# A change to a kernel

A Trainium2 kernel in raw Bass. Each change is traced through the code before it is run; then its result is given, and at the end why.

## The inputs

From the reference program:

~~~python
D_MODEL = 1024
BATCH = 1
SEQ = 256
DEPTH = 2
MLA_HEADS = 16
MLA_Q_RANK = 384
MLA_KV_RANK = 256
MLA_NOPE = 64
MLA_ROPE = 32
MLA_QK = MLA_NOPE + MLA_ROPE
MLA_V = 64
ROPE_THETA = 10000.0
Q_BLOCK = 128
GLA_HEADS = 4
GLA_DK = D_MODEL // 2 // GLA_HEADS
GLA_DV = D_MODEL // GLA_HEADS
GLA_GATE_RANK = 16
GLA_TAU = 16.0
GLA_CHUNK = 64
PEER_HEADS = 8
PEER_NKEYS = 128
PEER_EXPERTS = PEER_NKEYS * PEER_NKEYS
PEER_QDIM = 128
PEER_HALF = PEER_QDIM // 2
PEER_TOPK = 16
PEER_BLOCK = 128
NORM_EPS = 1e-6
N_MLA = (DEPTH + 1) // 2
N_GLA = DEPTH // 2
DEPTH_2 = 1
CHUNK = 64
D_CONV = 1024
CONV_WIDTH = 3
HEAD_DIM = 64
N_HEADS = 16
D_ATT = N_HEADS * HEAD_DIM
N_GROUPS = 4
EXPERTS_PER_GROUP = 8
N_EXPERTS = N_GROUPS * EXPERTS_PER_GROUP
TOP_K = 2
D_EXPERT = 512
MOE_BLOCK = 256
EPS = 1e-6
SPLITS = (D_CONV, D_CONV, D_CONV, D_ATT, D_ATT, D_ATT, N_HEADS, D_MODEL, D_MODEL)
D_IN_PROJ = sum(SPLITS)
_drawn_inputs = setup_inputs
def setup_inputs(seed=0):
    out = dict(first_inputs(seed))
    for name, value in second_inputs(seed + 1).items():
        if name != "x":
            out[name + "_2"] = value
    return out
def setup_inputs(seed=0):
    import zlib
    import numpy as np
    out = dict(_drawn_inputs(seed))
    spreads = {}
    factors = {'gla_b_g': 3.02, 'conv_b_2': 4.092, 'norm_final_g_2': 2.881}
    for name, (base, spread) in spreads.items():
        noise = np.random.default_rng([zlib.crc32(name.encode()), seed]).standard_normal(out[name].shape)
        drawn = base * np.exp(spread * noise) if base else spread * noise
        out[name] = __import__('jax').numpy.asarray(drawn.astype(out[name].dtype))
    for name, factor in factors.items():
        out[name] = (out[name] * factor).astype(out[name].dtype)
    return out
~~~

## The kernel

This version passes the check below. Parts that the changes do not touch are left out, as marked.

~~~python
import numpy as np
import concourse.bass as bass
from concourse import mybir
from contextlib import ExitStack
P = 128
S, D = 256, 1024
NT = S // P
KD = D // P
BANK = 512
EPS = 1e-6
NEG = -1e30
QR, KVR, ROPE, NOPE, DV = 384, 256, 32, 64, 64
H, QK = 16, NOPE + ROPE
HALF = ROPE // 2
GH, GDK, GDV, GR, CH = 4, 128, 256, 16, 64
TAU = 16.0
PH, PK, NKEYS = 8, 16, 128
NEXP = NKEYS * NKEYS
FH, FD = 16, 64
NG, EPG, NE, F = 4, 8, 32, 512
SLOTS = 64
ROUNDS = S // SLOTS
PAIRS = NE // 2
NW = 3
RU, RV = 8, 8
DIAGS, LEAD = 6, 2
BLK, LAG = 8, 12
AHEAD = LAG
NU = 4 * P
NB = 6
BEFORE = [("mla", 0), ("route", 0)]
BESIDE = [[("mla", 1), ("route", 1)], [("gla", 0), ("route", 2)], [("gla", 1), ("route", 3)], []]
AFTER = [("mix", 0), ("moe", 0)]
STAGES = BEFORE + [key for beside in BESIDE for key in beside] + AFTER
def attention_jobs(t):
    jobs = [f"S{t}_0", f"S{t}_1"]
    for g in range(H // 2):
        jobs.append(f"T{t}_{g}")
        if g + 2 < H // 2:
            jobs.append(f"S{t}_{g + 2}")
        jobs.append(f"O{t}_{g}")
    return jobs
def turned_jobs(t):
    return [f"oT{t}_0", f"oT{t}_1"]
def stage_jobs(stage, v):
    if stage == "mla":
        return (["x0", "x1", "down0", "down1", "cq", "ckv", "q0", "q1", "q2", "kv0", "kv1", "kv2", "kv3"]
                + [f"qT{i}" for i in range(4)] + [f"kT{i}" for i in range(4)] + attention_jobs(v) + turned_jobs(v) + ["out0", "out1"])
    if stage == "route":
        return ["x0", "x1", "q0", "q1"] + [f"s{i}" for i in range(4)]
    if stage == "gla":
        return ["x0", "x1", "q", "k", "v0", "v1", "r0", "r1", "low", "gate", "kd", "at", "kv00", "kv01", "kv10",
                "kv11", "o0", "o1", "oT0", "oT1", "out0", "out1"]
    if stage == "mix":
        return (["x00", "x01", "x10", "x11"]
                + [f"{m}{i}" for m in ("cc", "cu", "cb", "q", "k") for i in range(4)]
                + ["v00", "v01", "v10", "v11", "f"] + [f"{m}{i}" for m in ("gc", "ga") for i in range(4)]
                + attention_jobs(0) + attention_jobs(1) + turned_jobs(0) + turned_jobs(1)
                + [f"yc{i}" for i in range(4)] + [f"ya{i}" for i in range(4)] + ["o00", "o01", "o10", "o11"])
    return ["x00", "x01", "x10", "x11", "r0", "r1", "rank"]
def attention_order(t):
    return [f"m{t}_{g}" for g in range(H // 2)]
def stage_steps(kind, stage, v):
    if kind == "dve":
        if stage == "mla":
            return ["xn", "cos_arg", "lat", "qk"] + attention_order(v) + [f"n{v}", "resid"]
        if stage == "route":
            return ["xn", "shift", "ready"]
        if stage == "gla":
            return ["xn", "abs", "b", "qd", "kd", "at", "state1", "on", "state2", "resid"]
        if stage == "mix":
            return (["xn0", "xn1", "abs", "cum"] + attention_order(0) + attention_order(1)
                    + ["n0", "n1", "convy", "m", "resid"])
        return ["xn0", "xn1", "gshift", "eshift", "picked", "keys"]
    if stage == "mla":
        return ["trig"] + [f"e{v}_{g}" for g in range(H // 2)]
    if stage == "route":
        return ["exp"]
    if stage == "gla":
        return ["exp", "ln", "eb", "ekd"]
    if stage == "mix":
        return ["exp", "ln"] + [f"e{t}_{g}" for t in range(2) for g in range(H // 2)]
    return ["gexp", "eexp"]
def number(lists):
    out, n = {}, 0
    for key in STAGES:
        for name in lists(*key):
            n += 1
            out[key + (name,)] = n
    return out
JOB = number(stage_jobs)
STEP = {kind: number(lambda s, v, kind=kind: stage_steps(kind, s, v)) for kind in ("dve", "act")}
def stage_rows(stage, v):
    if stage == "mla":
        return {"x1": 2, "down0": 4, "down1": 3, "cq": 2, "q0": 1, "q1": 1, "q2": 1, "kv0": 1, "kv1": 1, "kv2": 1,
                "kv3": 10, "qT1": 1, "qT3": 1, "kT1": 1,
                **{f"{m}{v}_{g}": 1 for g in range(H // 2) for m in "TO"}, "out0": 3, "out1": 4}
    if stage == "route":
        return {"x1": 2, "q0": 3, "q1": 2, "s0": 1, "s1": 14, "s3": END[v] - sum(stage_rows(*PARTNER[v]).values()) - 22}
    return {"x1": 2, "q": 3, "k": 3, "v0": 3, "v1": 3, "r0": 3, "r1": 3, "low": 1, "gate": 8, "kd": 1, "at": 1,
            "kv01": 1, "kv11": 3, "o1": 5, "oT1": 1, "out0": 3, "out1": 4}
PARTNER = {1: ("mla", 1), 2: ("gla", 0), 3: ("gla", 1)}
READY = 12
END = {1: P - READY, 2: P - READY - LAG - 1, 3: P - READY - LAG - 1}
def row_targets():
    out, n = [0] * len(JOB), 0
    for g, beside in enumerate(BESIDE):
        n = g * P + LAG + 1 if g else 0
        for key in beside:
            more = stage_rows(*key)
            for name in stage_jobs(*key):
                n += more.get(name, 0)
                out[JOB[key + (name,)] - 1] = n
    return out
ROW_TARGET = row_targets()
class Rows:
    def __init__(self, take):
        self.take, self.n = take, 0
    def one(self):
        self.take(self.n)
        self.n += 1
    def until(self, n):
        while self.n < n:
            self.one()
    def upto(self, job):
        self.until(ROW_TARGET[job - 1])
    def part(self, job, i, n):
        at = ROW_TARGET[job - 2]
        self.until(at + (ROW_TARGET[job - 1] - at) * i // n)
    def close(self, g):
        self.until((g + 1) * P + LAG + (1 if g < 3 else 0))
def stage_pieces(stage, v):
    def two(w, names, c0=0):
        return [(w, c0, BANK, names[0]), (w, c0 + BANK, BANK, names[1])]
    if stage == "mla":
        return ([("attn_gain0", 0, D, "x1"), ("w_down", 0, BANK, "down0"), ("w_down", BANK, QR + KVR + ROPE - BANK, "down1")]
                + [("w_uq", i * BANK, BANK, f"q{i}") for i in range(3)]
                + [("w_ukv", i * BANK, BANK, f"kv{i}") for i in range(4)]
                + two("mla_w_o", ["out0", "out1"]))
    if stage == "route":
        return [(f"ffn_gain{v // 2}", 0, D, "x1")] + two(f"w_query{v // 2}", ["q0", "q1"])
    if stage == "gla":
        return ([("attn_gain1", 0, D, "x1"), ("gla_w_in", 0, BANK, "q"), ("gla_w_in", BANK, BANK, "k")]
                + two("gla_w_in", ["v0", "v1"], 2 * BANK) + two("gla_w_in", ["r0", "r1"], 4 * BANK)
                + [("gla_w_in", 6 * BANK, GR, "low")] + two("gla_w_o", ["out0", "out1"]))
    if stage == "mix":
# ... lines 147 to 154 left out
PIECES = [(key, piece) for key in STAGES for piece in stage_pieces(*key)]
def build(nc, a, out):
    f32, i32, u32 = mybir.dt.float32, mybir.dt.int32, mybir.dt.uint32
    ALU, ACT, AX = mybir.AluOpType, mybir.ActivationFunctionType, mybir.AxisListType
    X = AX.X
    ctx = ExitStack()
    with ctx:
        def sb(name, shape, dt=f32):
            return ctx.enter_context(nc.sbuf_tensor(name, shape, dt))
        def sem(name):
            return ctx.enter_context(nc.semaphore(name))
# ... lines 166 to 170 left out
        before = sb("before", [P, P])
        chunk_causal = sb("chunk_causal", [P, CH])
        iota16 = sb("iota16", [P, PK])
        iota64 = sb("iota64", [P, SLOTS])
        inv_freq = sb("inv_freq", [P, HALF])
        pos_i = sb("pos_i", [P, NT], i32)
        lat_gain = sb("lat_gain", [P, QR + KVR])
        qn_gain = sb("qn_gain", [P, QK])
# ... lines 179 to 181 left out
        w_g2 = sb("w_g2", [GR, GH * GDK])
        sub_keys = sb("sub_keys", [P, 2, NKEYS])
        conv_w = sb("conv_w", [P, 3, KD])
        conv_b = sb("conv_b", [P, KD])
# ... lines 186 to 193 left out
        px = sb("px", [P, 2, D])
        idx = sb("idx", [P, 2, P], i32)
        gate = sb("gate", [P, 2, P])
        hid = sb("hid", [P, P])
# ... lines 198 to 200 left out
        psum = ctx.enter_context(nc.psum_tensor("psum", [P, 8, BANK], f32))
        def carve(region, at, *shape):
            n = int(np.prod(shape))
            v = region[:, at:at + n]
            if len(shape) == 2:
                v = v.rearrange("p (a b) -> p a b", a=shape[0])
            if len(shape) == 3:
                v = v.rearrange("p (a b c) -> p a b c", a=shape[0], b=shape[1])
            return v
        xn = carve(work, 0, D)
        xT = carve(work, 1024, KD, P)
        m_lat, m_cT = carve(work, 2048, QR + KVR + ROPE), carve(work, 2720, 5, P)
# ... lines 213 to 221 left out
        k_V = carve(kept, 4096, NT, D)
        r_S = carve(work, 2048, 2 * PH, NKEYS)
        r_t = carve(work, 2048, PH, PK * PK)
        r_c = carve(work, 4096, PH, PK * PK)
        r_qT = carve(work, 4096, PH, P)
        r_val = carve(work, 6144, 2 * PH, PK)
        r_idx = carve(work, 6400, 2 * PH, PK)
        r_idf = carve(work, 6656, 2 * PH, PK)
        r_best = carve(work, 6912, PH, PK)
        r_pos = carve(work, 7040, PH, PK)
        r_ab = carve(work, 7168, 2, P)
        r_sel = carve(work, 7424, 2, P)
# ... lines 234 to 286 left out
        dve_step = sem("dve_step")
# ... lines 288 to 313 left out
        NCONST = 8
        SMALL_LOADS = 14
        def heads_of(g):
            return [4 * (g // 2) + g % 2, 4 * (g // 2) + g % 2 + 2]
        def job_bank(key, name):
            return psum[:, (JOB[key + (name,)] - 1) % NB, :]
        def piece_source(what, c0, n):
# ... lines 321 to 326 left out
            w = {"w_down": a["mla_w_down"], "w_uq": a["mla_w_uq"], "w_ukv": a["mla_w_ukv"], "mla_w_o": a["mla_w_o"],
                 "gla_w_in": a["gla_w_in"], "gla_w_o": a["gla_w_o"], "w_in_2": a["w_in_2"],
                 "w_conv_out": a["w_conv_out_2"], "w_att_out": a["w_att_out_2"], "w_out": a["w_out_2"],
                 "w_router": a["w_router"]}.get(what)
            if w is None:
                w = a["peer_w_query"][int(what[-1])]
            return w[:, c0:c0 + n].rearrange("(k p) n -> p k n", p=P)
        def piece_view(n):
            _, (what, c0, cols, _) = PIECES[n]
            if "gain" in what:
                return ring[:, n % NW, 0:D]
            k = {"w_uq": QR // P, "w_ukv": KVR // P}.get(what, KD)
            return ring[:, n % NW, 0:k * cols].rearrange("p (k n) -> p k n", k=k)
        def e_slot(s):
            if s < NW:
                base = ring[:, s, :]
            else:
                base = rows[:, (s - NW) * KD * BANK:(s - NW + 1) * KD * BANK]
            if s % 3 == 2:
                return base.rearrange("p (k n) -> p k n", k=F // P)
            return base.rearrange("p (k n) -> p k n", k=KD)
        @block.sync
        def _(sp):
            for t in range(NT):
                sp.dma_start(h[:, t, :], a["x"][t * P:(t + 1) * P, :]).then_inc(loaded, 16)
            for dst, src in ((pos_i[:, :], a["positions"]),
# ... lines 353 to 363 left out
                sp.dma_start(dst, src).then_inc(loaded, 16)
            for n, (key, (what, c0, cols, last)) in enumerate(PIECES):
                if n >= NW:
                    old_key, old = PIECES[n - NW]
# ... lines 368 to 371 left out
            def load_pair(r, i, n):
                for m in range(3):
                    for e in range(2):
                        s = 3 * e + m
                        if r or i:
                            if m < 2:
                                sp.wait_ge(e_gu_filled, 2 * n + m - 1)
                            else:
                                sp.wait_ge(e_y_filled, 2 * n)
                        w = (a["w_e_gate_2"], a["w_e_up_2"], a["w_e_down_2"])[m]
                        src = w[bass.ds(2 * i + e, 1), :, :].rearrange("e (k p) n -> p (e k) n", p=P)
                        sp.dma_start(e_slot(s), src).then_inc(e_w[s], 16)
            for i in range(PAIRS):
                load_pair(0, i, i)
            sp.wait_ge(dve_step, STEP["dve"][("moe", 0, "keys")])
            most = sp.value_load(e_cnt_i[0:1, 0:1], min_val=0, max_val=S)
            for r in range(1, ROUNDS):
# ... lines 389 to 392 left out
            sp.dma_start(out.rearrange("(t p) d -> p t d", p=P), e_out).then_inc(stored, 16)
            sp.wait_ge(stored, 16)
        @block.gpsimd
        def _(pool):
            pool.memset(ident[:], 0.0)
            pool.memset(causal, 0.0)
            pool.memset(ones[:], 1.0)
            pool.memset(before[:], 1.0)
            pool.memset(chunk_causal[:], 1.0)
            for j in range(HALF):
                pool.memset(inv_freq[:, j:j + 1], float(np.float32(10000.0) ** np.float32(-j / HALF)))
            pool.iota(iota16[:], [[1, PK]], base=0, channel_multiplier=0, allow_small_or_imprecise_dtypes=True)
            pool.iota(iota64[:], [[1, SLOTS]], base=0, channel_multiplier=0, allow_small_or_imprecise_dtypes=True)
            pool.memset(zeros, 0.0).then_inc(const_ready, 1)
            pool.wait_ge(const_ready, 1)
            pool.affine_select(out=ident[:], in_=ident[:], compare_op=ALU.not_equal, fill=1.0, base=0,
                               pattern=[[-1, P]], channel_multiplier=1)
            pool.affine_select(out=causal, in_=causal, compare_op=ALU.is_ge, fill=-NEG, base=0,
                               pattern=[[-1, P]], channel_multiplier=1)
            pool.affine_select(out=before[:], in_=before[:], compare_op=ALU.is_gt, fill=0.0, base=0,
                               pattern=[[1, P]], channel_multiplier=-1)
            second = rows[:, 0:CH]
            pool.affine_select(out=chunk_causal[:], in_=chunk_causal[:], compare_op=ALU.is_ge, fill=0.0, base=0,
                               pattern=[[1, CH]], channel_multiplier=-1)
            pool.affine_select(out=second, in_=ones[:, 0:CH], compare_op=ALU.is_ge, fill=0.0, base=CH,
                               pattern=[[1, CH]], channel_multiplier=-1).then_inc(const_ready, 1)
            pool.wait_ge(const_ready, 2)
            pool.affine_select(out=second, in_=second, compare_op=ALU.is_ge, fill=0.0, base=-CH,
                               pattern=[[0, CH]], channel_multiplier=1).then_inc(const_ready, 1)
            pool.wait_ge(const_ready, 3)
            pool.tensor_tensor(chunk_causal[:], chunk_causal[:], second, ALU.add).then_inc(const_ready, 1)
            def fetch_u(n):
                g, r = n // P, n % P
                if r == 0:
                    pool.wait_ge(dve_step, STEP["dve"][("route", g, "ready")])
                if n >= RU:
                    pool.wait_ge(u_used, n - RU + 1)
                pool.indirect_dma_start(out=u_rows[:, n % RU, :], out_offset=None, in_=a["peer_u"][g // 2],
                                        in_offset=bass.IndirectOffsetOnAxis(ap=idx[:, g % 2, r:r + 1], axis=0)
                                        ).then_inc(u_here[n % RU], 16)
            def fetch_v(n):
                g, r = n // P, n % P
                if n >= RV:
                    pool.wait_ge(v_used, n - RV + 1)
                pool.indirect_dma_start(out=v_rows[:, n % RV, :], out_offset=None, in_=a["peer_v"][g // 2],
                                        in_offset=bass.IndirectOffsetOnAxis(ap=idx[:, g % 2, r:r + 1], axis=0)
                                        ).then_inc(v_here[n % RV], 16)
            for n in range(NU + AHEAD):
                if n < NU:
                    fetch_u(n)
                if n >= AHEAD:
                    fetch_v(n - AHEAD)
        @block.vector
        def _(dve):
            links = [0]
            def link(ins):
                links[0] += 1
                ins.then_inc(dve_link, 1)
                dve.wait_ge(dve_link, links[0])
            def V(name, key):
                dve.sem_inc(dve_step, 1)
                done_names.append(key + (name,))
            done_names = []
            V_ = nc.vector
            last_got = [0]
            def got(key, name):
                last_got[0] = JOB[key + (name,)]
                rows_done.upto(last_got[0] - 1)
                dve.wait_ge(emptied, last_got[0])
            def act_got(key, name, job):
                rows_done.upto(JOB[key + (job,)])
                dve.wait_ge(act_step, STEP["act"][key + (name,)])
            def part(i, n):
                rows_done.part(last_got[0], i, n)
            def rstd(col, n, count):
                s = small[:, col:col + n]
                link(V_.tensor_scalar(s, s, 1.0 / count, EPS, ALU.mult, ALU.add))
                y, half = small[:, 80:80 + n], small[:, 100:100 + n]
                link(V_.tensor_scalar(half.bitcast(i32), s.bitcast(i32), 1, None, ALU.logical_shift_right))
                link(V_.tensor_scalar(y.bitcast(i32), half.bitcast(i32), -1.0, float(0x5f3759df), ALU.mult, ALU.add))
                for _ in range(4):
                    link(V_.scalar_tensor_tensor(half, y, -0.5, y, ALU.mult, ALU.mult))
                    link(V_.tensor_tensor(half, half, s, ALU.mult))
                    link(V_.scalar_tensor_tensor(y, half, 1.5, y, ALU.add, ALU.mult))
                link(V_.tensor_copy(s, y))
            def norm(src, dst, gain):
                link(V_.tensor_tensor_reduce(out=dst, in0=src, in1=src, scale=1.0, scalar=0.0, op0=ALU.mult,
                                             op1=ALU.add, accum_out=small[:, 0:1]))
                rstd(0, 1, D)
                link(V_.scalar_tensor_tensor(dst, src, small[:, 0:1], gain, ALU.mult, ALU.mult))
            piece = [0]
            def gain_piece():
                n = next(i for i in range(piece[0], len(PIECES)) if "gain" in PIECES[i][1][0])
                piece[0] = n + 1
                dve.wait_ge(weights[n % NW], 16 * (n // NW + 1))
                return piece_view(n)
            def attend(key, t, Sb, scale):
                w = (t + 1) * P
                for g in range(H // 2):
# ... lines 492 to 497 left out
                    bank = job_bank(key, f"S{t}_{g}")[:, 0:2 * w].rearrange("p (a w) -> p a w", a=2)
                    link(V_.scalar_tensor_tensor(s, bank, -scale, mask[:, 2 * P - w:].unsqueeze(1).to_broadcast([P, 2, w]),
                                                 ALU.mult, ALU.add))
                    link(V_.tensor_reduce(low, s, X, ALU.min))
                    V(f"m{t}_{g}", key)
            def divide(key, t, o):
                got(key, f"O{t}_7")
                den = small[:, 128 + H * t:128 + H * (t + 1)]
                o3 = o.rearrange("p (h d) -> p h d", h=H)
                link(V_.reciprocal(den, den))
                link(V_.tensor_tensor(o3, o3, den.unsqueeze(2).to_broadcast([P, H, DV]), ALU.mult))
                V(f"n{t}", key)
            def mla(t):
                key = ("mla", t)
                norm(h[:, t, :], xn, gain_piece())
                V("xn", key)
                tr, pf = m_trig, small[:, 16:17]
                ang, kk = tr[:, 0, :], tr[:, 1, :]
                link(V_.tensor_copy(pf, pos_i[:, t:t + 1]))
                link(V_.tensor_scalar(ang, inv_freq[:], pf, None, ALU.mult))
                link(V_.tensor_scalar(kk, ang, float(1 / (2 * np.pi)), 0.0, ALU.mult, ALU.add))
                ki = tr[:, 2, :].bitcast(i32)
                link(V_.tensor_copy(ki, kk))
                link(V_.tensor_copy(kk, ki))
                c1 = 6.28125
                c2 = float(np.float32(2 * np.pi - c1))
                c2h = float(np.round(c2 * 2 ** 21) / 2 ** 21)
                for c in (c1, c2h, float(2 * np.pi - c1 - c2h)):
                    link(V_.scalar_tensor_tensor(ang, kk, -c, ang, ALU.mult, ALU.add))
                lim = 3.1415925
                link(V_.tensor_scalar(tr[:, 3, :], ang, float(np.pi / 2), None, ALU.add))
                link(V_.tensor_scalar(kk, tr[:, 3, :], float(np.pi), float(-2 * np.pi), ALU.is_gt, ALU.mult))
                link(V_.tensor_tensor(kk, kk, tr[:, 3, :], ALU.add))
                link(V_.tensor_scalar(tr[:, 0:2, :], tr[:, 0:2, :], lim, -lim, ALU.min, ALU.max))
                V("cos_arg", key)
                got(key, "down1")
                for c, (o, n) in enumerate(((0, QR), (QR, KVR))):
                    link(V_.tensor_tensor_reduce(out=m_q.rearrange("p h d -> p (h d)")[:, 0:n], in0=m_lat[:, o:o + n], in1=m_lat[:, o:o + n],
                                                 scale=1.0, scalar=0.0, op0=ALU.mult, op1=ALU.add,
                                                 accum_out=small[:, 2 + c:3 + c]))
                    rstd(2 + c, 1, n)
                    link(V_.scalar_tensor_tensor(m_lat[:, o:o + n], m_lat[:, o:o + n], small[:, 2 + c:3 + c],
                                                 lat_gain[:, o:o + n], ALU.mult, ALU.mult))
                    part(c + 1, 3)
                V("lat", key)
                got(key, "kv3")
                link(V_.tensor_copy(m_k[:, :, NOPE:QK], m_lat[:, QR + KVR:].unsqueeze(1).to_broadcast([P, H, ROPE])))
                act_got(key, "trig", "x1")
                sin = m_trig[:, 2, :].unsqueeze(1).to_broadcast([P, H, HALF])
                cos = m_trig[:, 3, :].unsqueeze(1).to_broadcast([P, H, HALF])
                for i, (x, g) in enumerate(((m_q, qn_gain), (m_k, kn_gain))):
                    ss = small[:, 20:20 + H]
                    link(V_.tensor_tensor(m_sq, x, x, ALU.mult))
                    part(5 * i + 1, 10)
                    link(V_.tensor_reduce(ss, m_sq, X, ALU.add))
                    part(5 * i + 2, 10)
                    rstd(20, H, QK)
                    part(5 * i + 3, 10)
                    link(V_.tensor_tensor(x, x, ss.unsqueeze(2).to_broadcast([P, H, QK]), ALU.mult))
                    part(5 * i + 4, 10)
                    link(V_.tensor_tensor(x, x, g[:].unsqueeze(1).to_broadcast([P, H, QK]), ALU.mult))
                    x1, x2 = x[:, :, NOPE:NOPE + HALF], x[:, :, NOPE + HALF:QK]
                    t1, t2, t3, t4 = (m_rope[:, i] for i in range(4))
                    V_.tensor_tensor(t1, x1, cos, ALU.mult)
                    V_.tensor_tensor(t2, x2, sin, ALU.mult)
                    V_.tensor_tensor(t3, x2, cos, ALU.mult)
                    link(V_.tensor_tensor(t4, x1, sin, ALU.mult))
                    V_.tensor_tensor(x1, t1, t2, ALU.subtract)
                    link(V_.tensor_tensor(x2, t3, t4, ALU.add))
                    if i == 0:
                        part(5, 10)
                V("qk", key)
                attend(key, t, m_S, float(QK) ** -0.5)
                divide(key, t, m_o)
                got(key, "out1")
                link(V_.tensor_tensor(h[:, t, :], h[:, t, :], xn, ALU.add))
                V("resid", key)
            def top16(vals, idxs, src):
                link(V_.max(vals[:, 0:8], src))
                link(V_.max_index(idxs[:, 0:8], vals[:, 0:8], src))
                link(V_.match_replace(src, vals[:, 0:8], src, -3e38))
                link(V_.max(vals[:, 8:16], src))
                link(V_.max_index(idxs[:, 8:16], vals[:, 8:16], src))
            def route(v):
                key, b, t = ("route", v), v % 2, v % 2
                if v >= 2:
                    dve.wait_ge(experts_added, v - 1)
                norm(h[:, t, :], px[:, b, :], gain_piece())
                V("xn", key)
                ru, rp = r_idx.bitcast(u32), r_pos.bitcast(u32)
                for i in range(2 * PH):
                    if i % 8 == 0:
                        got(key, f"s{i // 4 + 1}")
                    top16(r_val[:, i, :], ru[:, i, :], r_S[:, i, :])
                    if i < 8:
                        part(i + 1, 8)
                    else:
                        part(i - 7, 22)
                link(V_.tensor_copy(r_idf, ru))
                val = r_val.rearrange("p (h c) k -> p h c k", c=2)
                c4 = r_c.rearrange("p h (a b) -> p h a b", a=PK)
                t4 = r_t.rearrange("p h (a b) -> p h a b", a=PK)
                full = [P, PH, PK, PK]
                link(V_.tensor_tensor(c4, val[:, :, 0, :].unsqueeze(3).to_broadcast(full),
                                      val[:, :, 1, :].unsqueeze(2).to_broadcast(full), ALU.add))
                for i in range(PH):
                    top16(r_best[:, i, :], rp[:, i, :], r_c[:, i, :])
                    part(i + 9, 22)
                gt = gate[:, b, :].rearrange("p (h k) -> p h k", h=PH)
                link(V_.tensor_tensor(gt, r_best, r_best[:, :, 0:1].to_broadcast([P, PH, PK]), ALU.subtract))
                V("shift", key)
                ai = r_ab.bitcast(i32)
                rpi = r_pos.bitcast(i32).rearrange("p h k -> p (h k)")
                link(V_.tensor_scalar(ai[:, 0, :], rpi, 4, None, ALU.logical_shift_right))
                link(V_.tensor_scalar(ai[:, 1, :], rpi, 15, None, ALU.bitwise_and))
                link(V_.tensor_copy(r_sel, ai))
                idf = r_idf.rearrange("p (h c) k -> p h c k", c=2)
                for c in range(2):
                    ab = r_sel[:, c, :].rearrange("p (h k) -> p h k", h=PH)
                    link(V_.tensor_tensor(t4, ab.unsqueeze(3).to_broadcast(full),
                                          iota16[:].unsqueeze(1).unsqueeze(1).to_broadcast(full), ALU.is_equal))
                    part(17 + 3 * c, 22)
                    link(V_.tensor_tensor(t4, t4, idf[:, :, c, :].unsqueeze(2).to_broadcast(full), ALU.mult))
                    part(18 + 3 * c, 22)
                    link(V_.tensor_reduce(r_ab[:, c, :].rearrange("p (h k) -> p h k", h=PH), t4, X, ALU.add))
                    part(19 + 3 * c, 22)
                link(V_.scalar_tensor_tensor(r_sel[:, 0, :], r_ab[:, 0, :], float(NKEYS), r_ab[:, 1, :], ALU.mult, ALU.add))
                link(V_.tensor_copy(idx[:, b, :], r_sel[:, 0, :]))
                act_got(key, "exp", "s3")
                den = small[:, 40:40 + PH]
                link(V_.tensor_reduce(den, gt, X, ALU.add))
                link(V_.reciprocal(den, den))
                link(V_.tensor_tensor(gt, gt, den.unsqueeze(2).to_broadcast([P, PH, PK]), ALU.mult))
                V("ready", key)
            def row(n):
                if n >= P + LAG and (n - LAG) % P == 0:
                    add_experts((n - LAG) // P - 1)
                if n < NU:
                    g, r = n // P, n % P
                    dve.wait_ge(u_here[n % RU], 16 * (n // RU + 1))
                    u = u_rows[:, n % RU, :]
                    V_.tensor_tensor_reduce(out=u, in0=u, in1=px[:, g % 2, :], scale=1.0, scalar=0.0, op0=ALU.mult,
                                            op1=ALU.add, accum_out=hid[:, r:r + 1]).then_inc(u_used, 1)
                n -= LAG - LEAD - BLK
                if n >= BLK and n % BLK == 0 and n <= NU:
                    g, r = (n - BLK) // P, (n - BLK) % P
                    c = slice(r, r + BLK)
                    dve.wait_ge(gelu_ready, n // BLK)
                    V_.tensor_tensor(wgt[:, c], gel[:, c], gate[:, g % 2, c], ALU.mult).then_inc(wgt_ready, 1)
            rows_done = Rows(row)
            def add_experts(g):
                t = g % 2
                dve.wait_ge(v_used, (g + 1) * P)
                V_.tensor_tensor(h[:, t, :], h[:, t, :], psum[:, 6:8, :].rearrange("p a b -> p (a b)"),
                                 ALU.add).then_inc(experts_added, 1)
                dve.wait_ge(experts_added, g + 1)
            def log_sigmoid_abs(z, e):
                link(V_.scalar_tensor_tensor(e, z, -1.0, z, ALU.mult, ALU.max))
            def gla(t):
                key = ("gla", t)
                if t == 0:
                    link(V_.memset(g_state, 0.0))
                norm(h[:, t, :], xn, gain_piece())
                V("xn", key)
                got(key, "gate")
                log_sigmoid_abs(g_z, g_e)
                V("abs", key)
                part(2, 8)
                dve.wait_ge(act_step, STEP["act"][key + ("ln",)])
                link(V_.scalar_tensor_tensor(g_z, g_z, 0.0, g_e, ALU.min, ALU.subtract))
                link(V_.tensor_scalar(g_z, g_z, 1.0 / TAU, None, ALU.mult))
                for hh in range(GH):
                    for c in range(2):
                        cs = slice(c * CH, (c + 1) * CH)
                        last = V_.tensor_tensor_scan(g_b[:, hh, cs], ones[:, 0:CH], g_z[:, hh, cs], 0.0, ALU.mult, ALU.add)
                link(last)
                V("b", key)
                part(5, 8)
                dve.wait_ge(act_step, STEP["act"][key + ("eb",)])
                V_.tensor_tensor(g_qT, g_qT, g_eb, ALU.mult)
                link(V_.tensor_tensor(g_enb, g_kT, g_enb, ALU.mult))
                V("qd", key)
                part(7, 8)
                dve.wait_ge(act_step, STEP["act"][key + ("ekd",)])
                link(V_.tensor_tensor(g_kd, g_kT, g_kd, ALU.mult))
                V("kd", key)
                got(key, "at")
                link(V_.scalar_tensor_tensor(g_at, g_at, 3e38, chunk_causal[:].unsqueeze(1).to_broadcast([P, GH, CH]),
                                             ALU.min, ALU.mult))
                V("at", key)
                got(key, "kv01")
                kv = [x.rearrange("p (h v) -> p h v", h=GH) for x in g_kv]
# ... lines 690 to 695 left out
                o3 = g_o.rearrange("p (h v) -> p h v", h=GH)
                sq = xn.rearrange("p (h v) -> p h v", h=GH)
                ss = small[:, 50:50 + GH]
                link(V_.tensor_tensor(sq, o3, o3, ALU.mult))
                part(1, 5)
                link(V_.tensor_reduce(ss, sq, X, ALU.add))
                part(2, 5)
                rstd(50, GH, GDV)
                part(3, 5)
                link(V_.tensor_tensor(o3, o3, ss.unsqueeze(2).to_broadcast([P, GH, GDV]), ALU.mult))
                link(V_.tensor_tensor(o3, o3, on_gain[:].unsqueeze(1).to_broadcast([P, GH, GDV]), ALU.mult))
                part(4, 5)
                link(V_.tensor_tensor(g_o, g_o, g_r, ALU.mult))
                V("on", key)
# ... lines 710 to 714 left out
                got(key, "out1")
                link(V_.tensor_tensor(h[:, t, :], h[:, t, :], xn, ALU.add))
                V("resid", key)
            def mix(v):
                key = ("mix", 0)
                gain = gain_piece()
                for t in range(NT):
                    if t:
                        got(key, "x01")
                    norm(h[:, t, :], x_xn, gain)
                    V(f"xn{t}", key)
                V_.memset(x_z[:, :, 0:2], 0.0)
                got(key, "cu3")
# ... lines 728 to 733 left out
                got(key, "f")
                link(V_.scalar_tensor_tensor(x_nf_(), x_f[0:FH], -1.0, x_f[0:FH], ALU.mult, ALU.max))
                V("abs", key)
                act_got(key, "ln", "f")
                link(V_.scalar_tensor_tensor(x_f[0:FH], x_f[0:FH], 0.0, x_nf_(), ALU.min, ALU.subtract))
                link(V_.tensor_tensor_scan(x_cum[0:FH, 0:P], ones[0:FH, :], x_f[0:FH, 0:P], 0.0, ALU.mult, ALU.add))
                link(V_.tensor_tensor_scan(x_cum[0:FH, P:S], ones[0:FH, :], x_f[0:FH, P:S], x_cum[0:FH, P - 1:P],
                                           ALU.mult, ALU.add))
                link(V_.tensor_scalar(x_ncum[0:FH], x_cum[0:FH], -1.0, None, ALU.mult))
                V("cum", key)
                attend(key, 0, x_S, 1.0)
# ... lines 745 to 757 left out
            def x_nf_():
                return x_xn[0:FH, 0:S]
# ... lines 760 to 869 left out
        def _(act):
            A_ = nc.scalar
            done_jobs, done_steps, links = [], [], [0]
            def empty(key, name, *moves):
                act.wait_ge(filled, JOB[key + (name,)])
                for dst, src, func, scale, bias in moves:
                    last = A_.activation(dst, src, func, scale=scale, bias=bias) if bias is not None else \
                        A_.activation(dst, src, func, scale=scale)
                last.then_inc(emptied, 1)
                done_jobs.append(key + (name,))
                if name != "gate":
                    rows_done.upto(JOB[key + (name,)])
            def copy(key, name, dst, cols=None, scale=1.0, func=ACT.Copy, parts=P):
                src = job_bank(key, name)
                if cols is not None:
                    src = src[:, 0:cols]
                src = src[0:parts]
                n = len(dst.shape)
                if n == 3:
                    src = src.rearrange("p (a b) -> p a b", a=dst.shape[1])
                empty(key, name, (dst, src, func, scale, None))
            def seen(key, name):
                act.wait_ge(dve_step, STEP["dve"][key + (name,)])
            def A(name, key, last):
                last.then_inc(act_step, 1)
                done_steps.append(key + (name,))
            def link(ins):
                links[0] += 1
                ins.then_inc(act_link, 1)
                act.wait_ge(act_link, links[0])
            def attend(key, t, Sb, pT, o):
                w = (t + 1) * P
                def exps(g):
                    seen(key, f"m{t}_{g}")
                    for e in range(2):
                        s = Sb[:, g % 2, e * w:(e + 1) * w]
                        den = 128 + H * t + heads_of(g)[e]
                        low = 8 + 2 * (g % 2) + e
                        last = A_.activation(s, s, ACT.Exp, scale=-1.0, bias=small[:, low:low + 1], accum_out=small[:, den:den + 1])
                        if e == 0:
                            last.then_inc(emptied, 1)
                            done_jobs.append(key + (f"S{t}_{g}",))
                    A(f"e{t}_{g}", key, last)
                    rows_done.upto(JOB[key + (f"S{t}_{g}",)])
# ... lines 914 to 921 left out
            def turn(key, t, oT):
                for i in range(2):
                    copy(key, f"oT{t}_{i}", oT[:, 4 * i:4 * i + 4, :])
            def mla(t):
                key = ("mla", t)
                for i in range(2):
# ... lines 928 to 947 left out
                for i in range(2):
                    copy(key, f"out{i}", xn[:, i * BANK:(i + 1) * BANK])
            def route(v):
                key = ("route", v)
                for i in range(2):
                    copy(key, f"x{i}", xT[:, 4 * i:4 * i + 4, :])
                for i in range(2):
                    copy(key, f"q{i}", r_qT[:, 4 * i:4 * i + 4, :])
                for i in range(4):
                    halves = r_S.rearrange("p (h c) n -> p h c n", c=2)
                    copy(key, f"s{i}", halves[:, 4 * (i // 2):4 * (i // 2) + 4, i % 2, :])
                seen(key, "shift")
                A("exp", key, A_.activation(gate[:, v % 2, :], gate[:, v % 2, :], ACT.Exp))
            def row(n):
                if n >= BLK and n % BLK == 0 and n <= NU:
                    r = (n - BLK) % P
                    c = slice(r, r + BLK)
                    act.wait_ge(u_used, n)
                    A_.activation(gel[:, c], hid[:, c], ACT.Gelu).then_inc(gelu_ready, 1)
                n -= LAG - LEAD
                if 0 <= n < NU:
                    if n % BLK == 0:
                        act.wait_ge(wgt_ready, n // BLK + 1)
                    if n >= DIAGS:
                        act.wait_ge(v_used, n - DIAGS + 1)
                    A_.activation(diag[:, n % DIAGS, :], ident[:], ACT.Copy, scale=wgt[:, n % P:n % P + 1]).then_inc(diag_ready, 1)
            rows_done = Rows(row)
            def gla(t):
                key = ("gla", t)
                for i in range(2):
# ... lines 978 to 989 left out
                A("exp", key, last)
                act.wait_ge(act_step, STEP["act"][key + ("exp",)])
                A("ln", key, A_.activation(g_e, g_e, ACT.Ln, bias=1.0))
                rows_done.part(JOB[key + ("gate",)], 2, 8)
# ... lines 994 to 1015 left out
            def mix(v):
# ... lines 1017 to 1029 left out
                A("exp", key, A_.activation(nf, nf, ACT.Exp, scale=-1.0))
                act.wait_ge(act_step, STEP["act"][key + ("exp",)])
                A("ln", key, A_.activation(nf, nf, ACT.Ln, bias=1.0))
                for m, dst in (("gc", x_gc), ("ga", x_ga)):
# ... lines 1034 to 1046 left out
            def moe(v):
# ... lines 1048 to 1062 left out
                def pair(r, i, n):
# ... lines 1064 to 1073 left out
                    for c in range(2):
                        act.wait_ge(e_y_filled, 2 * n + c + 1)
                        A_.activation(e_y[:, c * BANK:(c + 1) * BANK], psum[:, 4 + c, :], ACT.Copy).then_inc(e_y_read, 1)
                act.wait_ge(dve_step, STEP["dve"][key + ("keys",)])
                for i in range(PAIRS):
                    pair(0, i, i)
# ... lines 1080 to 1098 left out
        def _(pe):
            mm, tp = nc.tensor.matmul, nc.tensor.transpose
            done_jobs, piece = [], [0]
            def seen(key, name):
                pe.wait_ge(dve_step, STEP["dve"][key + (name,)])
            def got(key, name):
                pe.wait_ge(emptied, JOB[key + (name,)])
            def open_bank(key, name):
                n = JOB[key + (name,)]
                if n > NB:
                    pe.wait_ge(emptied, n - NB)
                return job_bank(key, name)
            def close(key, name, last):
                last.then_inc(filled, 1)
                done_jobs.append(key + (name,))
                rows_done.upto(JOB[key + (name,)])
            def next_piece():
                while "gain" in PIECES[piece[0]][1][0]:
                    piece[0] += 1
                n = piece[0]
                piece[0] += 1
                pe.wait_ge(weights[n % NW], 16 * (n // NW + 1))
                return piece_view(n)
            def transposes(key, name, sources):
                bank, at = open_bank(key, name), 0
                for s in sources:
                    parts, n = s.shape[1], s.shape[0]
                    last = tp(bank[0:parts, at:at + n], s, ident[0:n, 0:n])
                    at += n
                close(key, name, last)
            def chunks(x, i):
                return [x[:, c * P:(c + 1) * P] for c in range(4 * i, 4 * i + 4)]
            def project(key, name, lhs, rhs, kn, cols):
                bank = open_bank(key, name)
                for k in range(kn):
                    last = mm(bank[:, 0:cols], lhs(k), rhs(k), start=k == 0, stop=k == kn - 1)
                close(key, name, last)
            def project_T(key, name, w, cols, x, n):
                bank = open_bank(key, name)
                for i, c0 in enumerate(cols):
                    for k in range(KD):
                        last = mm(bank[:, i * n:(i + 1) * n], w[:, k, c0:c0 + P], x[:, k, :], start=k == 0, stop=k == KD - 1)
                close(key, name, last)
            def attend(key, t, score, Sb, pT, vals):
                w = (t + 1) * P
                def scores(g):
                    bank = open_bank(key, f"S{t}_{g}")
                    last = score(g, [bank[:, e * w:(e + 1) * w] for e in range(2)], w)
                    close(key, f"S{t}_{g}", last)
                scores(0)
                scores(1)
                for g in range(H // 2):
                    pe.wait_ge(act_step, STEP["act"][key + (f"e{t}_{g}",)])
                    transposes(key, f"T{t}_{g}", [Sb[:, g % 2, c * P:(c + 1) * P] for c in range(2 * (t + 1))])
                    if g + 2 < H // 2:
# ... lines 1154 to 1162 left out
            def turn(key, t, o):
                seen(key, f"n{t}")
                for i in range(2):
                    transposes(key, f"oT{t}_{i}", chunks(o, i))
            def mla(t):
                key = ("mla", t)
                seen(key, "xn")
# ... lines 1170 to 1192 left out
                def score(g, banks, w):
                    for e in range(2):
                        last = mm(banks[e], m_qT[0:QK, heads_of(g)[e], :], k_T[0:QK, heads_of(g)[e], 0:w], start=True, stop=True)
                    return last
# ... lines 1197 to 1199 left out
                for i in range(2):
                    w = next_piece()
                    project(key, f"out{i}", lambda k: m_oT[:, k, :], lambda k: w[:, k, :], KD, BANK)
            def route(v):
                key, b = ("route", v), v % 2
                seen(key, "xn")
# ... lines 1206 to 1218 left out
            def row(n):
                n -= LAG
                if n < 0:
                    return
                g, r = n // P, n % P
                if r == 0 and g:
                    pe.wait_ge(experts_added, g)
                pe.wait_ge(v_here[n % RV], 16 * (n // RV + 1))
                pe.wait_ge(diag_ready, n + 1)
                for c in range(2):
                    last = mm(psum[:, 6 + c, :], diag[:, n % DIAGS, :], v_rows[:, n % RV, c * BANK:(c + 1) * BANK],
                              start=r == 0, stop=r == P - 1)
                last.then_inc(v_used, 1)
            rows_done = Rows(row)
            def gla(t):
                key = ("gla", t)
                seen(key, "xn")
# ... lines 1236 to 1295 left out
                def pair_T(m, x):
                    for i in range(2):
                        w = next_piece()
                        for j in range(2):
                            project_T(key, f"{m}{2 * i + j}", w, [(2 * j + e) * P for e in range(2)], x, S)
# ... lines 1301 to 1315 left out
                    def score(g, banks, w):
                        for e, hh in enumerate(heads_of(g)):
                            half = slice(hh % 2 * FD, (hh % 2 + 1) * FD)
                            mm(banks[e], x_q[half, hh // 2, t * P:(t + 1) * P], x_k[half, hh // 2, 0:w], start=True, stop=False)
                            pick = ident[0:FH, hh:hh + 1].to_broadcast([FH, P])
                            last = mm(banks[e], pick, x_ncum[0:FH, 0:w], start=False, stop=True)
                        return last
# ... lines 1323 to 1419 left out
def kernel(**inputs):
# ... lines 1421 to 1425 left out
    def cols(v, k):
        return v.reshape(k, 128).T
# ... lines 1428 to 1447 left out
    for name, v in given.items():
        v = _np.ascontiguousarray(v)
        arrays[f"in_{name}"] = v
        a[name] = nc.dram_tensor(f"in_{name}", v.shape, _mybir.dt.from_np(v.dtype), kind="ExternalInput").ap()
    a["peer_u"], a["peer_v"] = [a["peer_u0"], a["peer_u1"]], [a["peer_v0"], a["peer_v1"]]
    out = nc.dram_tensor("out_0", (256, 1024), _mybir.dt.float32, kind="ExternalOutput").ap()
# ... lines 1454 to 1457 left out
~~~

## The check

Each version is built for the chip and then run in the instruction-level simulator with its race detector on. The run must end, and the outputs must be finite and agree with the reference within bounds. A version can fail by a data race, a semaphore race, a deadlock, NaN or inf, wrong values, a read of memory that it has not written, or a refusal by the build. The simulator fills memory that was never written with NaN and refuses most reads of bytes that still belong to an earlier tile.

## Change 1, to the kernel above

~~~diff
--- before.py
+++ after.py
@@ -65,7 +65,7 @@
         if stage == "mla":
             return ["xn", "cos_arg", "lat", "qk"] + attention_order(v) + [f"n{v}", "resid"]
         if stage == "route":
-            return ["xn", "shift", "ready"]
+            return ["xn"] + [f"ready{q}" for q in range(PH // 2)] + ["shift"]
         if stage == "gla":
             return ["xn", "abs", "b", "qd", "kd", "at", "state1", "on", "state2", "resid"]
         if stage == "mix":
@@ -96,20 +96,19 @@
                 "kv3": 10, "qT1": 1, "qT3": 1, "kT1": 1,
                 **{f"{m}{v}_{g}": 1 for g in range(H // 2) for m in "TO"}, "out0": 3, "out1": 4}
     if stage == "route":
-        return {"x1": 2, "q0": 3, "q1": 2, "s0": 1, "s1": 14, "s3": END[v] - sum(stage_rows(*PARTNER[v]).values()) - 22}
+        return {"s3": 10} if v == 0 else {"x1": 2, "q0": 3, "q1": 2, "s0": 1, "s1": 12}
     return {"x1": 2, "q": 3, "k": 3, "v0": 3, "v1": 3, "r0": 3, "r1": 3, "low": 1, "gate": 8, "kd": 1, "at": 1,
             "kv01": 1, "kv11": 3, "o1": 5, "oT1": 1, "out0": 3, "out1": 4}
-PARTNER = {1: ("mla", 1), 2: ("gla", 0), 3: ("gla", 1)}
-READY = 12
-END = {1: P - READY, 2: P - READY - LAG - 1, 3: P - READY - LAG - 1}
 def row_targets():
     out, n = [0] * len(JOB), 0
-    for g, beside in enumerate(BESIDE):
-        n = g * P + LAG + 1 if g else 0
+    for g, beside in enumerate([BEFORE] + BESIDE, -1):
+        n = max(n, g * P + LAG + 1 if g > 0 else 0)
         for key in beside:
-            more = stage_rows(*key)
+            more = stage_rows(*key) if key != ("mla", 0) else {}
             for name in stage_jobs(*key):
                 n += more.get(name, 0)
+                if name == "s3" and g >= 0:
+                    n = (g + 1) * P
                 out[JOB[key + (name,)] - 1] = n
     return out
 ROW_TARGET = row_targets()
@@ -423,8 +422,8 @@
             pool.tensor_tensor(chunk_causal[:], chunk_causal[:], second, ALU.add).then_inc(const_ready, 1)
             def fetch_u(n):
                 g, r = n // P, n % P
-                if r == 0:
-                    pool.wait_ge(dve_step, STEP["dve"][("route", g, "ready")])
+                if r % (2 * PK) == 0:
+                    pool.wait_ge(dve_step, STEP["dve"][("route", g, f"ready{r // (2 * PK)}")])
                 if n >= RU:
                     pool.wait_ge(u_used, n - RU + 1)
                 pool.indirect_dma_start(out=u_rows[:, n % RU, :], out_offset=None, in_=a["peer_u"][g // 2],
@@ -585,50 +584,52 @@
                 norm(h[:, t, :], px[:, b, :], gain_piece())
                 V("xn", key)
                 ru, rp = r_idx.bitcast(u32), r_pos.bitcast(u32)
-                for i in range(2 * PH):
-                    if i % 8 == 0:
-                        got(key, f"s{i // 4 + 1}")
-                    top16(r_val[:, i, :], ru[:, i, :], r_S[:, i, :])
-                    if i < 8:
-                        part(i + 1, 8)
-                    else:
-                        part(i - 7, 22)
-                link(V_.tensor_copy(r_idf, ru))
                 val = r_val.rearrange("p (h c) k -> p h c k", c=2)
+                idf = r_idf.rearrange("p (h c) k -> p h c k", c=2)
                 c4 = r_c.rearrange("p h (a b) -> p h a b", a=PK)
                 t4 = r_t.rearrange("p h (a b) -> p h a b", a=PK)
-                full = [P, PH, PK, PK]
-                link(V_.tensor_tensor(c4, val[:, :, 0, :].unsqueeze(3).to_broadcast(full),
-                                      val[:, :, 1, :].unsqueeze(2).to_broadcast(full), ALU.add))
-                for i in range(PH):
-                    top16(r_best[:, i, :], rp[:, i, :], r_c[:, i, :])
-                    part(i + 9, 22)
+                full = [P, 2, PK, PK]
+                for q in range(PH // 2):
+                    if q < 2:
+                        got(key, ("s1", "s3")[q])
+                    at, n = (0, 7) if q == 0 else (7 * (q - 1), 21)
+                    hs, cs = slice(2 * q, 2 * q + 2), slice(2 * q * PK, 2 * (q + 1) * PK)
+                    for i in range(4):
+                        top16(r_val[:, 4 * q + i, :], ru[:, 4 * q + i, :], r_S[:, 4 * q + i, :])
+                        if i % 2:
+                            part(at + i // 2 + 1, n)
+                    link(V_.tensor_copy(r_idf[:, 4 * q:4 * q + 4, :], ru[:, 4 * q:4 * q + 4, :]))
+                    link(V_.tensor_tensor(c4[:, hs], val[:, hs, 0, :].unsqueeze(3).to_broadcast(full),
+                                          val[:, hs, 1, :].unsqueeze(2).to_broadcast(full), ALU.add))
+                    for i in range(2):
+                        part(at + i + 3, n)
+                        top16(r_best[:, 2 * q + i, :], rp[:, 2 * q + i, :], r_c[:, 2 * q + i, :])
+                    part(at + 5, n)
+                    ai = r_ab.bitcast(i32)[:, :, cs]
+                    rpi = r_pos.bitcast(i32).rearrange("p h k -> p (h k)")[:, cs]
+                    link(V_.tensor_scalar(ai[:, 0, :], rpi, 4, None, ALU.logical_shift_right))
+                    link(V_.tensor_scalar(ai[:, 1, :], rpi, 15, None, ALU.bitwise_and))
+                    link(V_.tensor_copy(r_sel[:, :, cs], ai))
+                    for c in range(2):
+                        ab = r_sel[:, c, cs].rearrange("p (h k) -> p h k", h=2)
+                        link(V_.tensor_tensor(t4[:, hs], ab.unsqueeze(3).to_broadcast(full),
+                                              iota16[:].unsqueeze(1).unsqueeze(1).to_broadcast(full), ALU.is_equal))
+                        link(V_.tensor_tensor(t4[:, hs], t4[:, hs], idf[:, hs, c, :].unsqueeze(2).to_broadcast(full), ALU.mult))
+                        link(V_.tensor_reduce(r_ab[:, c, cs].rearrange("p (h k) -> p h k", h=2), t4[:, hs], X, ALU.add))
+                        if c == 0:
+                            part(at + 6, n)
+                    link(V_.scalar_tensor_tensor(r_sel[:, 0, cs], r_ab[:, 0, cs], float(NKEYS), r_ab[:, 1, cs], ALU.mult, ALU.add))
+                    link(V_.tensor_copy(idx[:, b, cs], r_sel[:, 0, cs]))
+                    V(f"ready{q}", key)
+                    part(at + 7, n)
                 gt = gate[:, b, :].rearrange("p (h k) -> p h k", h=PH)
                 link(V_.tensor_tensor(gt, r_best, r_best[:, :, 0:1].to_broadcast([P, PH, PK]), ALU.subtract))
                 V("shift", key)
-                ai = r_ab.bitcast(i32)
-                rpi = r_pos.bitcast(i32).rearrange("p h k -> p (h k)")
-                link(V_.tensor_scalar(ai[:, 0, :], rpi, 4, None, ALU.logical_shift_right))
-                link(V_.tensor_scalar(ai[:, 1, :], rpi, 15, None, ALU.bitwise_and))
-                link(V_.tensor_copy(r_sel, ai))
-                idf = r_idf.rearrange("p (h c) k -> p h c k", c=2)
-                for c in range(2):
-                    ab = r_sel[:, c, :].rearrange("p (h k) -> p h k", h=PH)
-                    link(V_.tensor_tensor(t4, ab.unsqueeze(3).to_broadcast(full),
-                                          iota16[:].unsqueeze(1).unsqueeze(1).to_broadcast(full), ALU.is_equal))
-                    part(17 + 3 * c, 22)
-                    link(V_.tensor_tensor(t4, t4, idf[:, :, c, :].unsqueeze(2).to_broadcast(full), ALU.mult))
-                    part(18 + 3 * c, 22)
-                    link(V_.tensor_reduce(r_ab[:, c, :].rearrange("p (h k) -> p h k", h=PH), t4, X, ALU.add))
-                    part(19 + 3 * c, 22)
-                link(V_.scalar_tensor_tensor(r_sel[:, 0, :], r_ab[:, 0, :], float(NKEYS), r_ab[:, 1, :], ALU.mult, ALU.add))
-                link(V_.tensor_copy(idx[:, b, :], r_sel[:, 0, :]))
                 act_got(key, "exp", "s3")
                 den = small[:, 40:40 + PH]
                 link(V_.tensor_reduce(den, gt, X, ALU.add))
                 link(V_.reciprocal(den, den))
                 link(V_.tensor_tensor(gt, gt, den.unsqueeze(2).to_broadcast([P, PH, PK]), ALU.mult))
-                V("ready", key)
             def row(n):
                 if n >= P + LAG and (n - LAG) % P == 0:
                     add_experts((n - LAG) // P - 1)
~~~

### Trace

1. Hunks in order.
 - `stage_steps`: route's DVE steps become xn, ready0..ready3, shift. This renumbers `dve_step`.
 - `stage_rows` / `row_targets`: route 0 gets `{"s3": 10}`, s1 gets 12 instead of 14, s3 of routes 1..3 is pinned to `(g + 1) * P`, and BEFORE joins the loop with g=-1. This moves the row schedule of PE, ACT and DVE.
 - `fetch_u`: four waits per group on `ready{r // 32}` replace one.
 - `route` on DVE: the work is split into four quarters of two heads. It touches r_S, r_t, r_c, r_val, r_idx, r_idf, r_best, r_pos, r_ab, r_sel, idx, gate, and of the jobs it waits on s1 and s3 only. The final `V("ready")` goes.

2. Step names against issue order. DVE issues `V("xn")`, then `V(f"ready{q}")` for q=0..3, then `V("shift")`, which is the list's order, so each number matches its increment. ACT's `seen(key, "shift")` still finds its key. Another "ready" lookup in the partly omitted route, moe or mix lines cannot be judged.

3. Row targets by hand. For g=-1, n=0; mla 0 adds nothing and route 0's s3 is 10. For g=0, n = max(10, 0) = 10. The mla 1 entries sum to 53, so out1 is 63; x1, q0, q1, s0, s1 give 65, 68, 70, 71, 83; s2 is 83; s3 is 128. For g=1 the start is max(128, 141) = 141; gla adds 48 (189), route reaches 209 at s1, and s3 is 256. For g=2 the start is 269, then 337 and 384. The sequence never falls, so `until` is always well ordered.

4. Part counts. For q=0 there are parts 1..7 of 7 on s1. For q=1,2,3, `at` is 0, 7, 14 with n=21, on s3. Within a quarter the calls are +1, +2, +3, +4, +5, +6, +7. The last call of q=3 is 21 of 21, so row 128, 256 or 384 is reached, and 10 in route 0.

5. Does quarter 0 overwrite scores not yet used? r_t and r_S both start at work 2048. Heads 2q, 2q+1 of r_t cover 512q..512q+511 and r_S entries 4q..4q+3 cover the same words, already consumed by the four `top16` calls. ACT may still be copying s2 and s3, whose destination is `halves[:, 4 * (i // 2):4 * (i // 2) + 4, ...]`, heads 4..7, at offsets 1024..2047. Quarter 0 writes offsets 0..511. Disjoint.

6. Does quarter 0 overwrite r_qT while PE needs it? r_c and r_qT both start at 4096. r_c heads 0,1 take 4096..4607, which is r_qT heads 0..3. s0 and s1 produce the scores of heads 0..3, and `got(key, "s1")` waits for `emptied` at s1, hence after those matmuls filled their banks. s2 and s3 belong to heads 4..7, at 4608..5119. Quarter 1 writes exactly those words and waits on s3 first. Quarters 2 and 3 lie above 5120. The score matmuls are left out; the destinations printed for s0..s3 are consistent with this split.

7. Values per quarter. Four entries 4q..4q+3 are heads 2q, 2q+1 times two halves, so `idf[:, hs, c, :]` has everything before use. `ai` aliases r_ab, but `tensor_copy(r_sel[:, :, cs], ai)` is linked before the reduction rewrites r_ab. `r_sel[:, 0, cs]` is overwritten only after both c passes. Shapes are [P, 2, 16, 16] on both sides of the broadcast add, the `is_equal` and the `mult`, and each dependent pair has a `link` wait. The operations and dtypes are those of the old code on smaller slices.

8. Is idx ordered against the fetches? Columns 32q..32q+31 are written by the linked copy, then `V(f"ready{q}")`. `fetch_u` waits at r=0, 32, 64, 96 for ready0..3, and Pool issues in order; `fetch_v` of a row comes 12 iterations later. Overwriting idx[:, b] of group v-2 is covered by `dve.wait_ge(experts_added, v - 1)`, which follows all `v_used` of that group.

9. Can the removed final "ready" expose gate? gate is read by the DVE in `V_.tensor_tensor(wgt[:, c], gel[:, c], gate...)`. In group 0 that first happens at row 10 (10-2=8). Route 0 stops at rows 0..9, so normalisation, linked, precedes it. Group 1's first is row 138, beyond the 128 rows of route 1. The same holds for 256 and 384.

10. Deadlock in route 0? After the s3 copy ACT has incremented `emptied`, then runs rows 0..9; row 8 waits `u_used` 8. DVE passes `got("s3")` and runs rows 0..9 in quarters 1..3, needing idx columns 0..9, given by ready0. Pool's fetch 8 waits `u_used` 1, which row 0 supplies. DVE waits for no gelu before row 10. ACT then reaches "shift". PE returns early for n < 12.

11. Deadlock in mla 1 from the shift by 10? ACT's row 10 follows x1 and waits `wgt_ready` 1. DVE gives `cos_arg` without needing it, then `got(key, "down1")` runs rows up to 16; row 10 needs `gelu_ready` 1, already made in route 0. PE's row 12 needs v row 0, fetched after u row 12, which needs `u_used` 5. Clear; parts of mla and attend are left out.

12. Route 1, middle and end. `got("s1")` runs to 71, quarter 0 to 83, `got("s3")` to 83 before waiting. ACT after s1 needs at most DVE row 82 (`wgt_ready` 10), which quarter 0 runs. After s3, ACT's rows to 127 need `wgt_ready` 15, from DVE row 122, itself waiting on gelu 15 from ACT row 120. PE's row 127 needs v row 115, which Pool issues right after u row 127, before fetch 128 waits on ready0. No cycle, and ready0 is signalled while DVE has run at most 83 rows anyway. For 256: v row 243 follows u row 255, whose ready3 came in route 1.

13. WAR on hid and px. Row 128 rewrites hid[:, 0] after DVE has waited for gelu 15 at row 122. px[:, b] of route v is rewritten after the `experts_added` wait for v ≥ 2, and route 1 uses the other half. Fetching u rows during route 0 writes `u_rows`, which mla 1 and route 1 already had to tolerate.

14. Weighing. No fault was found. The riskiest new access is r_c heads 0,1 over r_qT while s2 and s3 may run; `got(key, ("s1", "s3")[q])` closes it, given the per-head split. The second risk, rows before route 0 ends, is closed by ready0 and the target 10. The forecast is a pass, with residual risk in omitted lines.

Verdict before the run: it passes the check (chance of passing: 85 in 100).

### Result

The version passed the check. It also gave the right result on a Trainium2 chip.

## Why change 1 passed

A near version read memory that it had not written, or went out of bounds:

~~~text
RuntimeError: Attempt to read data for sbuf tensor gate (id: 33) accessed memory that's uninitialized
~~~

From that version to this one:

~~~diff
--- before.py
+++ after.py
@@ -97,5 +97,5 @@
                 **{f"{m}{v}_{g}": 1 for g in range(H // 2) for m in "TO"}, "out0": 3, "out1": 4}
     if stage == "route":
-        return {"s3": 14} if v == 0 else {"x1": 2, "q0": 3, "q1": 2, "s0": 1, "s1": 12}
+        return {"s3": 10} if v == 0 else {"x1": 2, "q0": 3, "q1": 2, "s0": 1, "s1": 12}
     return {"x1": 2, "q": 3, "k": 3, "v0": 3, "v1": 3, "r0": 3, "r1": 3, "low": 1, "gate": 8, "kd": 1, "at": 1,
             "kv01": 1, "kv11": 3, "o1": 5, "oT1": 1, "out0": 3, "out1": 4}
~~~

The easiest place to break is the first read of `gate`. In `row`, the DVE subtracts `LAG - LEAD - BLK` = 2, so `V_.tensor_tensor(wgt[:, c], gel[:, c], gate[:, g % 2, c], ALU.mult)` first runs at row 10, reading columns 0..7 of group 0. Route 0 writes `gate` only after its four quarters: the `ALU.subtract` into `gt`, then ACT's Exp, then the linked multiply by `den`.

All of route 0's rows run before that, in the `part` calls of quarters 1 to 3. So the target of s3 must not exceed 10. `{"s3": 10}` runs rows 0..9; row 10 falls in mla 1, behind the linked normalisation on the same queue.

The near version's 14 let row 10 run once 14 * i // 21 reached 11, that is at i = 17, inside quarter 3, before anything had written `gate`. Its message names `gate` as uninitialized; this multiply is the likely reader.

Later routes are safe because s3 stops at 128, 256 and 384, while the first reads of groups 1, 2 and 3 come at rows 138, 266 and 394. The rule comes from the code; the message confirms the consequence.

The trace in hindsight. The forecast was right. Steps 9 and 10 decided it: "In group 0 that first happens at row 10 (10-2=8). Route 0 stops at rows 0..9". That is exactly the limit the near version crossed. The row targets (63, 83, 209, 337), the 21 parts, the `wgt_ready` 10 and 15 waits and the work offsets all recount as stated. The score matmuls in step 6 and parts of mla and attend in step 11 rested on left-out lines; the pass settles both for this run. Step 14 put the r_c over r_qT overlap first and the target 10 second, while the near version failed on the second.

To carry over. When work of a later stage is scheduled by a row count inside the stage that prepares its operands, find the first row that reads each operand and check that the count stops at or below it until the operand's last write. Here the `gate` read starts at row 10, so a target of 10 holds and 14 does not.
